# A change to a kernel

A Trainium2 kernel in raw Bass. Each change is traced through the code before it is run; then its result is given, and at the end why.

## The inputs

From the reference program:

~~~python
D_MODEL = 1024
BATCH = 1
SEQ = 512
DEPTH = 1
D_MIX = D_MODEL
M_HEADS = 4
M_HEAD_DIM = 128
D_MLSTM = M_HEADS * M_HEAD_DIM
D_GMLP = D_MIX - D_MLSTM
G_GROUPS = 4
G_DIM = D_GMLP // G_GROUPS
CHUNK = 128
CONV_K = 4
N_EXPERTS = 32
TOP_K = 4
D_FF = D_MODEL
SWIGLU_LIMIT = 7.0
SWIGLU_ALPHA = 1.702
MOE_BLOCK = 128
EPS = 1e-6
PROJ_SIZES = (D_MLSTM, D_MLSTM, D_MLSTM, D_MLSTM, M_HEADS, M_HEADS, D_GMLP, D_GMLP)
D_PROJ = sum(PROJ_SIZES)
kernel_name = "hybrid_mlstm_gmlp_moe"
_drawn_inputs = setup_inputs
def setup_inputs(seed: int = 0) -> dict:
    key = jax.random.key(seed)
    ks = jax.random.split(key, 24)
    nrm = lambda k, shape, s: jax.random.normal(k, shape, jnp.float32) * s
    L = DEPTH
    return {
        "x": nrm(ks[0], (BATCH, SEQ, D_MODEL), 1.0),
        "norm1_gain": 1.0 + nrm(ks[1], (L, D_MODEL), 0.05),
        "w_in": nrm(ks[2], (L, D_MODEL, D_PROJ), D_MODEL ** -0.5),
        "conv_qk": nrm(ks[3], (L, CONV_K, 2 * D_MLSTM), CONV_K ** -0.5),
        "b_igate": nrm(ks[4], (L, M_HEADS), 0.1),
        "b_fgate": jnp.linspace(3.0, 6.0, M_HEADS, dtype=jnp.float32)[None] + nrm(ks[5], (L, M_HEADS), 0.1),
        "mlstm_norm_gain": 1.0 + nrm(ks[6], (L, M_HEADS, M_HEAD_DIM), 0.05),
        "gmlp_ln_gain": 1.0 + nrm(ks[7], (L, D_GMLP), 0.05),
        "w_spatial": nrm(ks[8], (L, G_GROUPS, CHUNK, CHUNK), CHUNK ** -0.5),
        "b_spatial": 1.0 + nrm(ks[9], (L, G_GROUPS, CHUNK), 0.1),
        "gmlp_out_gain": 1.0 + nrm(ks[10], (L, D_GMLP), 0.05),
        "w_out": nrm(ks[11], (L, D_MIX, D_MODEL), D_MIX ** -0.5),
        "norm2_gain": 1.0 + nrm(ks[12], (L, D_MODEL), 0.05),
        "w_router": nrm(ks[13], (L, D_MODEL, N_EXPERTS), D_MODEL ** -0.5),
        "b_router": nrm(ks[14], (L, N_EXPERTS), 0.01),
        "w_up": nrm(ks[15], (L, N_EXPERTS, D_MODEL, 2 * D_FF), D_MODEL ** -0.5),
        "b_up": nrm(ks[16], (L, N_EXPERTS, 2 * D_FF), 0.02),
        "w_down": nrm(ks[17], (L, N_EXPERTS, D_FF, D_MODEL), D_FF ** -0.5),
        "b_down": nrm(ks[18], (L, N_EXPERTS, D_MODEL), 0.02),
        "final_gain": 1.0 + nrm(ks[19], (D_MODEL,), 0.05),
    }
def setup_inputs(seed=0):
    import zlib
    import numpy as np
    out = dict(_drawn_inputs(seed))
    spreads = {}
    factors = {'b_igate': 64.0, 'b_up': 6.246, 'b_down': 7.218}
    for name, (base, spread) in spreads.items():
        noise = np.random.default_rng([zlib.crc32(name.encode()), seed]).standard_normal(out[name].shape)
        drawn = base * np.exp(spread * noise) if base else spread * noise
        out[name] = __import__('jax').numpy.asarray(drawn.astype(out[name].dtype))
    for name, factor in factors.items():
        out[name] = (out[name] * factor).astype(out[name].dtype)
    return out
~~~

## The kernel

This version passes the check below. Parts that the changes do not touch are left out, as marked.

~~~python
import concourse.bass as bass
from concourse import mybir
from contextlib import ExitStack
f32 = mybir.dt.float32
f16 = mybir.dt.float16
i32 = mybir.dt.int32
u32 = mybir.dt.uint32
ALU = mybir.AluOpType
ACT = mybir.ActivationFunctionType
AXX = mybir.AxisListType.X
P = 128
T = 512
D = 1024
NT = T // P
NK = D // P
H = 4
HD = 128
DH = H * HD
NE = 32
TOPK = 4
BT = 32
NBMAX = T * TOPK // BT + NE
NROW = (T + BT) * H
QC = D // H
LIMIT = 7.0
ALPHA = 1.702
EPS = 1e-6
BIG = 3.0e38
def hybrid_layer(nc, x, norm1_gain, w_in, conv_qk, b_igate, b_fgate, mlstm_norm_gain, gmlp_ln_gain,
# ... lines 30 to 32 left out
    with ctx:
        def sb(name, shape, dt=f32):
            return ctx.enter_context(nc.sbuf_tensor(name, shape, dt))
        def sem(name):
            return ctx.enter_context(nc.semaphore(name))
        def sems(name, n):
            return [sem(f"{name}{i}") for i in range(n)]
        hres = nc.dram_tensor("hres", (NROW, QC), f32, kind="Internal").ap()
        hsrow = nc.dram_tensor("hsrow", (NROW, QC), f32, kind="Internal").ap()
        WSZ = 24576
        W = [sb("W0", [P, WSZ]), sb("W1", [P, WSZ])]
        UPH = NK * 2 * 512
        def up(par):
            return W[par][:, 0:2 * UPH].rearrange("p (k g h c) -> p k g h c", k=NK, g=2, h=2)
        def down(par):
            return W[par][:, 2 * UPH:3 * UPH].rearrange("p (k n) -> p k n", k=NK)
        ident = sb("ident", [P, P])
        n2g = sb("n2g", [P, NK])
        idx_tab = sb("idx_tab", [P, NBMAX], u32)
        gate_tab = sb("gate_tab", [P, NBMAX + 1])
        base_tab = sb("base_tab", [P, NE + 2], i32)
        idx_g = sb("idx_g", [P, 1], u32)
# ... lines 55 to 58 left out
        def m(n):
            off[0] += n
            return misc[:, off[0] - n:off[0]]
# ... lines 62 to 81 left out
        R = W[1]
        xnT = R[:, 0:4096].rearrange("p (k t) -> p k t", k=NK)
        HT = R[:, 0:2048].rearrange("p (b k t) -> p b k t", b=2, k=NK)
        HS = R[:, 2048:4096].rearrange("p (b n) -> p b n", b=2)
        qkpre = R[:, 4096:8216].rearrange("p (f t) -> p f t", f=8)
        WT = R[:, 4096:6144].rearrange("p (c n) -> p c n", c=NT)
        kw = R[:, 6144:7680].rearrange("p (c n) -> p c n", c=3)
        logits = misc[:, 1024:1152].rearrange("p (c n) -> p c n", c=NT)
        qkT = R[:, 8216:12312].rearrange("p (f t) -> p f t", f=8)
        osig = R[:, 12312:14360].rearrange("p (c n) -> p c n", c=NT)
        sigtmp = R[:, 12312:13336].rearrange("p (b n) -> p b n", b=2)
        ug = R[:, 14360:16408].rearrange("p (c n) -> p c n", c=NT)
        vg = R[:, 16408:18456].rearrange("p (c n) -> p c n", c=NT)
        G = R[:, 18456:24576]
        xin = G[:, 0:4096].rearrange("p (c n) -> p c n", c=NT)
        cm = [G[0:H, 768 * i:768 * (i + 1)].rearrange("p (c t) -> p c t", c=NT) for i in range(2)]
        Q = G[0:H, 1536:3584].rearrange("p (q c t) -> p q c t", q=4, c=NT)
        bT = G[0:H, 3584:4096].rearrange("p (c t) -> p c t", c=NT)
        mp = G[0:H, 4096:4101]
        Ml = G[0:H, 4104:4108]
        AT = G[:, 0:1024].rearrange("p (b n) -> p b n", b=2)
        ND = G[:, 1024:1540].rearrange("p (h d) -> p h d", h=H)
        Cst = G[:, 1540:2056].rearrange("p (h d) -> p h d", h=H)
        hnT = G[:, 2572:4620].rearrange("p (b k t) -> p b k t", b=2, k=NK)
        negM = G[0:H, 4620:5132].rearrange("p (c t) -> p c t", c=NT)
        wr = G[:, 5136:5392].rearrange("p (k n) -> p k n", k=NK)
        rb = G[:, 5392:5424]
        wg = G[:, 5424:5488].rearrange("p (k n) -> p k n", k=NK)
        sel = G[0:H, 5608:6120].rearrange("p (h t) -> p h t", h=H)
        grp = [W[0][:, 4096 * i:4096 * (i + 1)].rearrange("p (k n) -> p k n", k=NK) for i in range(6)]
        QG, KG, VG, VGG, UG, OG = 4, 5, 0, 1, 2, 3
        wo = W[0][:, 2 * UPH:3 * UPH].rearrange("p (k n) -> p k n", k=NK)
        S = W[0][:, UPH:2 * UPH]
        xres = S[:, 0:4096].rearrange("p (c n) -> p c n", c=NT)
        hcat = S[:, 4096:8192].rearrange("p (c n) -> p c n", c=NT)
        vsqj = G[:, 2056:2568]
        sq1k = misc[:, 0:1024]
        wsp_src = ug[:, 0, :].rearrange("p (g s) -> p g s", g=H)
        rows_src = ug[0:60, 1, 0:P]
        st_f = W[0][:, 9216:9220]
        off[0] = 8216
        def r(n):
            off[0] += n
            return R[:, off[0] - n:off[0]]
        v8 = r(32).rearrange("p (c n) -> p c n", c=NT)
        i8 = r(32).bitcast(u32).rearrange("p (c n) -> p c n", c=NT)
        idxf = r(16).rearrange("p (c k) -> p c k", c=NT)
        gate = r(16).rearrange("p (c k) -> p c k", c=NT)
        gsum = r(4)
        grec = r(4)
        OH = r(512).rearrange("p (c k e) -> p c k e", c=NT, k=TOPK)
        OHD = r(512).rearrange("p (c k e) -> p c k e", c=NT, k=TOPK)
        Mk = r(128).rearrange("p (c e) -> p c e", c=NT)
        pos = r(128).rearrange("p (c e) -> p c e", c=NT)
        iota_i = r(96).bitcast(i32)
        iota_f = r(96)
        tokm_i = r(4).bitcast(i32)
        tokm = r(4)
        part_i = r(4).bitcast(i32)
        partf = r(4)
        ones = r(128)
        stri = r(128)
        tre = r(36)
        cnt = r(8)
        cnt_i = cnt.bitcast(i32)
        nbb = r(128)
        bbs = r(36)
        dest = r(16)
        lo, hi = r(16), r(16)
        Mk16 = r(64).bitcast(f16).rearrange("p (c e) -> p c e", c=NT)
        ones16, stri16 = r(64).bitcast(f16), r(64).bitcast(f16)
        iota16 = r(48).bitcast(f16)
        lo16, hi16 = r(8).bitcast(f16), r(8).bitcast(f16)
        U16 = r(256).bitcast(f16).rearrange("p (a t) -> p a t", a=16)
        UT16 = r(256).bitcast(f16).rearrange("p (a t) -> p a t", a=16)
        G16 = r(768).bitcast(f16).rearrange("p (a g) -> p a g", a=16)
        Ug = r(512).rearrange("p (a t) -> p a t", a=16)
        G32 = r(1536).rearrange("p (a g) -> p a g", a=16)
        rowf = r(96)
        zrow = r(256)
        B = [ctx.enter_context(nc.psum_tensor(f"B{i}", [P, 512], f32)) for i in range(8)]
        s_tile = sems("s_tile", NT)
        s_gb, s_gtab = sem("s_gb"), sem("s_gtab")
        s_rows, s_wg, s_small, s_late = sem("s_rows"), sem("s_wg"), sem("s_small"), sem("s_late")
        s_grp = sems("s_grp", 6)
        s_wo, s_xres = sem("s_wo"), sem("s_xres")
        s_const = sem("s_const")
        s_xsq, s_xs, s_xT, s_xTe = sem("s_xsq"), sem("s_xs"), sem("s_xT"), sem("s_xTe")
        s_rT, s_rTe = sem("s_rT"), sem("s_rTe")
        s_gates, s_gneg, s_gln, s_lf = sem("s_gates"), sem("s_gneg"), sem("s_gln"), sem("s_lf")
        s_btok, s_rtok, s_rbT, s_q, s_tq, s_tqe = (sem("s_btok"), sem("s_rtok"), sem("s_rbT"), sem("s_q"),
                                                  sem("s_tq"), sem("s_tqe"))
        s_proj, s_pev = sem("s_proj"), sem("s_pev")
        s_conv, s_sig, s_qk = sem("s_conv"), sem("s_sig"), sem("s_qk")
        s_vnm, s_vsq, s_vh = sem("s_vnm"), sem("s_vsq"), sem("s_vh")
        s_wspT, s_wspe, s_wspm = sem("s_wspT"), sem("s_wspe"), sem("s_wspm")
        s_sp, s_hg, s_hsq, s_hgr = sem("s_sp"), sem("s_hg"), sem("s_hsq"), sem("s_hgr")
        s_nm, s_s, s_k = sem("s_nm"), sem("s_s"), sem("s_k")
        s_at, s_e, s_wt, s_kw = sem("s_at"), sem("s_e"), sem("s_wt"), sem("s_kw")
        s_p, s_nd = sem("s_p"), sem("s_nd")
        s_xc, s_lsq, s_hm = sem("s_xc"), sem("s_lsq"), sem("s_hm")
        s_hT, s_hTe, s_out, s_h, s_h2, s_hs = (sem("s_hT"), sem("s_hTe"), sem("s_out"), sem("s_h"), sem("s_h2"),
                                              sem("s_hs"))
        s_nT, s_nTe, s_lg, s_lge = sem("s_nT"), sem("s_nTe"), sem("s_lg"), sem("s_lge")
        s_rowst = sems("s_rowst", NT)
        s_trash = sem("s_trash")
        s_z = sem("s_z")
        s_rc, s_v8, s_ex = sem("s_rc"), sem("s_v8"), sem("s_ex")
        s_mk, s_cnt, s_nbb, s_bb, s_ug, s_tabs, s_tab = (sem("s_mk"), sem("s_cnt"), sem("s_nbb"), sem("s_bb"),
                                                                sem("s_ug"), sem("s_tabs"), sem("s_tab"))
        s_w = [[sems(f"s_w{par}_{third}_", 4) for third in range(3)] for par in range(2)]
        s_bias = sems("s_bias", 2)
        s_bz, s_bc = sem("s_bz"), sem("s_bc")
        m_xg, m_xp, m_xT = sem("m_xg"), sem("m_xp"), sem("m_xT")
        m_u = sems("m_u", 2)
        m_z, m_gl, m_sg, m_lc, m_t, m_act, m_A, m_aT = (sem(n) for n in ("m_z", "m_gl", "m_sg", "m_lc", "m_t", "m_act",
                                                                        "m_A", "m_aT"))
        m_y, m_yb, m_ys, m_sc, m_is, m_ig = sem("m_y"), sem("m_yb"), sem("m_ys"), sem("m_sc"), sem("m_is"), sem("m_ig")
        m_sd = sem("m_sd")
        f_sq, f_out = sem("f_sq"), sem("f_out")
        f_ready, f_y, f_r = sem("f_ready"), sem("f_y"), sem("f_r")
        s_xr, s_vr, s_hsr, s_lr, s_hr = sem("s_xr"), sem("s_vr"), sem("s_hsr"), sem("s_lr"), sem("s_hr")
        ch = {n: sem(f"chain_{n}") for n in ("dve", "pool", "act")}
        def chained(eng, name):
            n = [0]
            def link(ins):
                n[0] += 1
                ins.then_inc(ch[name], 1)
                eng.wait_ge(ch[name], n[0])
            return link
        def wcols(c0):
            return w_in[0, :, c0:c0 + 512].rearrange("(k p) n -> p k n", p=P)
        def load_up(eng, par, half_k, e, part):
            k = NPART * half_k + part
            src = w_up[0, e].rearrange("e (k p) n -> (e p) k n", p=P)
            eng.dma_start(W[par][:, 2048 * k:2048 * (k + 1)], src[:, k]).then_inc(s_w[par][half_k][part], 16)
        def load_down(eng, par, e, part):
            ks = slice(2 * part, 2 * part + 2)
            src = w_down[0, e].rearrange("e (k p) n -> (e p) k n", p=P)
            eng.dma_start(down(par)[:, ks, :], src[:, ks]).then_inc(s_w[par][2][part], 16)
        NPART = 4
        AHEAD = 3
        def load_all(eng, par, h_or_down, e):
            for part in range(NPART):
                load_down(eng, par, e, part) if h_or_down == 2 else load_up(eng, par, h_or_down, e, part)
        def load_bias(eng, par, e):
            up = b_up[0, e].rearrange("e (a j c) -> (e j) a c", j=H, c=128)
            dn = b_down[0, e].rearrange("e (j c) -> (e j) c", j=H)
            eng.dma_start(bias_up[par][0:P:BT, :].rearrange("p (a c) -> p a c", c=128), up).then_inc(s_bias[par], 16)
            eng.dma_start(bias_dn[par][0:P:BT, :], dn).then_inc(s_bias[par], 16)
        NBIAS = 2 * 16
        block = ctx.enter_context(nc.Block())
        @block.sync
        def _(sp):
# ... lines 236 to 251 left out
            def load_parts(par, third, parts):
                e = slice(par, par + 1)
                for part in parts:
                    load_down(sp, par, e, part) if third == 2 else load_up(sp, par, third, e, part)
# ... lines 256 to 287 left out
            with sp.Fori(1, NE // 2) as i:
                for par in range(2):
                    e = bass.ts(2 * i + par, 1)
                    done = sp.value_load(base_tab[0:1, bass.ts(2 * i + (par - 1), 1)], min_val=1, max_val=NBMAX - 1)
                    for n in range(3 * NPART):
                        third, part = divmod(n, NPART)
# ... lines 294 to 305 left out
                        load_down(sp, par, e, part) if third == 2 else load_up(sp, par, third, e, part)
            done = sp.value_load(base_tab[0:1, NE - 1:NE], min_val=1, max_val=NBMAX - 1)
            sp.wait_ge(m_y, done)
            sp.nop(nofuse=True)
            sp.dma_start(W[0][:, 4096:5120], final_gain.rearrange("(a n) -> a n", a=1).broadcast_to([P, D]))\
                .then_inc(s_late, 16)
            sp.wait_ge(f_ready, 1)
# ... lines 313 to 321 left out
        def _(pool):
# ... lines 323 to 336 left out
            def rstd(col, n, done):
                link(pool.tensor_scalar(col, col, 1.0 / n, EPS, ALU.mult, ALU.add))
                pool.tensor_tensor(col, col, half[:, 0:col.shape[1]], ALU.pow).then_inc(done, 1)
# ... lines 340 to 346 left out
            def heads(c):
                pool.wait_ge(s_lsq, H * (c + 1))
                rstd(st[:, 24:28], HD, s_lr)
            def gate_in(c):
                pool.wait_ge(s_vsq, c + 1)
                rstd(st[:, 16 + c:17 + c], DH, s_vr)
            def gate_out(c):
                pool.wait_ge(s_hsq, c + 1)
                rstd(st[:, 20 + c:21 + c], DH, s_hsr)
# ... lines 356 to 361 left out
            pool.memset(misc[:, BIAS0:BIAS0 + 2 * (512 + QC)], 0.0).then_inc(s_bz, 1)
            pool.iota(iota_i, pattern=[[1, NBMAX]], base=0, channel_multiplier=0).then_inc(s_rc, 1)
            pool.iota(tokm_i, pattern=[[P, NT]], base=-T, channel_multiplier=1).then_inc(s_rc, 1)
            pool.iota(part_i[:, 0:1], pattern=[[0, 1]], base=0, channel_multiplier=1).then_inc(s_rc, 1)
# ... lines 366 to 384 left out
            pool.wait_ge(s_tab, 1)
            total = pool.value_load(base_tab[0:1, NE:NE + 1], min_val=NE, max_val=NBMAX - 1)
            def gather(g):
                pool.tensor_copy(idx_g[:], idx_tab[:, bass.ts(g, 1)]).then_inc(m_ig, 1)
                pool.wait_ge(m_ig, g + 1)
                pool.nop(nofuse=True)
                pool.indirect_dma_start(out=xg, out_offset=None, in_=hsrow,
                                        in_offset=bass.IndirectOffsetOnAxis(ap=idx_g[:, 0:1], axis=0))\
                    .then_inc(m_xg, 16)
            def scatter(g):
                pool.tensor_copy(idx_s[:], idx_tab[:, bass.ts(g, 1)]).then_inc(m_is, 1)
                pool.wait_ge(m_is, g + 1)
                pool.wait_ge(m_ys, g + 1)
                pool.nop(nofuse=True)
                pool.indirect_dma_start(out=hres, out_offset=bass.IndirectOffsetOnAxis(ap=idx_s[:, 0:1], axis=0),
                                        in_=ysb, in_offset=None, compute_op=ALU.add).then_inc(m_sc, 16)
# ... lines 401 to 406 left out
            with pool.Fori(2, total) as g:
# ... lines 408 to 412 left out
                scatter(g - 1)
            final = pool.value_load(base_tab[0:1, NE + 1:NE + 2], min_val=NE - 1, max_val=NBMAX - 2)
            pool.wait_ge(m_sc, 16 * final)
            pool.nop(nofuse=True)
# ... lines 417 to 426 left out
        def _(act):
            link = chained(act, "act")
            act.dma_start(wg, w_in[0, :, 2048:2056].rearrange("(k p) n -> p k n", p=P)).then_inc(s_wg, 16)
            act.dma_start(bg[:, 0:4], b_igate.broadcast_to([P, H])).then_inc(s_gb, 16)
            act.dma_start(bg[:, 4:8], b_fgate.broadcast_to([P, H])).then_inc(s_gb, 16)
            for c in range(NT):
                act.wait_ge(s_tile[c], 16)
                act.activation(qkT[:, 2 * c:2 * c + 2, :], xin[:, c, :].rearrange("p (a n) -> p a n", a=2), ACT.Square,
                               accum_out=st[:, c:c + 1]).then_inc(s_xsq, 1)
            act.dma_start(lng, gmlp_ln_gain.broadcast_to([P, DH])).then_inc(s_small, 16)
            act.dma_start(rb, b_router.broadcast_to([P, NE])).then_inc(s_small, 16)
            act.dma_start(wr, w_router[0].rearrange("(k p) n -> p k n", p=P)).then_inc(s_late, 16)
            act.dma_start(wsp_src, w_spatial[0].rearrange("g t s -> t g s")).then_inc(s_late, 16)
# ... lines 440 to 462 left out
            def sigmoid_o(c):
                act.wait_ge(s_proj, 13 + c)
                act.activation(osig[:, c, :], B[c % 2][:], ACT.Sigmoid).then_inc(s_pev, 1)
            def gelu_vg(c):
                act.wait_ge(s_proj, 17 + 2 * c)
                act.activation(vg[:, c, :], B[0][:], ACT.Gelu_apprx_tanh, accum_out=st[:, 8 + c:9 + c])\
                    .then_inc(s_pev, 1)
            def gelu_u(c):
                act.wait_ge(s_proj, 18 + 2 * c)
                act.activation(ug[:, c, :], B[1][:], ACT.Gelu_apprx_tanh).then_inc(s_pev, 1)
            def after_squares():
                if squares[0]:
                    act.wait_ge(*squares[0])
            squares = [None]
            def squares_vg(c):
                act.wait_ge(s_vnm, c + 1)
                after_squares()
                act.activation(vsqj, vg[:, c, :], ACT.Square, bias=st[:, 12 + c:13 + c],
                               accum_out=st[:, 16 + c:17 + c]).then_inc(s_vsq, 1)
                squares[0] = (s_vsq, c + 1)
            def squares_gating(c):
                act.wait_ge(s_hg, c + 1)
                after_squares()
                act.activation(vsqj, hcat[:, c, DH:D], ACT.Square, accum_out=st[:, 20 + c:21 + c]).then_inc(s_hsq, 1)
                squares[0] = (s_hsq, c + 1)
            def exps(c):
                act.wait_ge(s_at, c + 1)
                act.activation(AT[:, c % 2, :], AT[:, c % 2, :], ACT.Exp).then_inc(s_e, 1)
                if c < NT - 1:
                    act.wait_ge(s_k, c + 1)
                    for h in range(H):
                        act.activation(kw[:, c, HD * h:HD * (h + 1)], B[4][:, HD * h:HD * (h + 1)], ACT.Copy,
                                       scale=tq[:, 1, c, h:h + 1]).then_inc(s_kw, 1)
            def squares_heads(c):
                act.wait_ge(s_xc, c + 1)
                after_squares()
                for h in range(H):
                    act.activation(vsqj[:, HD * h:HD * (h + 1)], hcat[:, c, HD * h:HD * (h + 1)], ACT.Square,
                                   accum_out=st[:, 24 + h:25 + h]).then_inc(s_lsq, 1)
                squares[0] = (s_lsq, H * (c + 1))
            def squares_h(c):
                act.wait_ge(s_h, 2 * (c + 1))
                if c >= 1:
                    act.wait_ge(s_h2, c)
                act.activation(sq1k, xres[:, c, :], ACT.Square, accum_out=st[:, 40 + c:41 + c]).then_inc(s_h2, 1)
# ... lines 508 to 516 left out
            act.wait_ge(s_v8, 1)
            act.activation(gate, gate, ACT.Exp).then_inc(s_ex, 1)
            act.wait_ge(s_tab, 1)
            total = act.value_load(base_tab[0:1, NE:NE + 1], min_val=NE, max_val=NBMAX - 1)
            with act.Fori(0, total) as g:
                act.wait_ge(m_gl, g + 1)
# ... lines 523 to 528 left out
        def _(dve):
            link = chained(dve, "dve")
            V = nc.vector
            V.memset(qkpre[:, :, 0:3], 0.0)
            link(V.memset(vaug[:, :, :, HD:HD + 1], 1.0))
            def x_norm(c):
                dve.wait_ge(s_xr, c + 1)
                V.tensor_scalar(xin[:, c, :], xin[:, c, :], st[:, c:c + 1], None, ALU.mult).then_inc(s_xs, 1)
            x_norm(0)
            for c in range(NT):
# ... lines 539 to 545 left out
                for hf in range(2):
                    i = 2 * c + hf
                    dve.wait_ge(s_xT, i + 1)
                    V.tensor_tensor(xnT[:, 4 * hf:4 * hf + 4, P * c:P * (c + 1)],
                                    B[6 + hf][:].rearrange("p (k t) -> p k t", k=4),
                                    rowsT[:, 4 * hf:4 * hf + 4].unsqueeze(2).broadcast_to([P, 4, P]), ALU.mult)\
                        .then_inc(s_xTe, 1)
            dve.wait_ge(s_gates, 1)
            dve.wait_ge(s_gb, 32)
            link(V.tensor_tensor(gf, B[4][:, 0:32].rearrange("p (c n) -> p c n", c=NT),
                                 bg.unsqueeze(1).broadcast_to([P, NT, 8]), ALU.add))
            link(V.tensor_scalar(gtmp, gf[:, :, 4:8], -1.0, None, ALU.mult))
            V.tensor_tensor(gtmp, gtmp, gf[:, :, 4:8], ALU.min).then_inc(s_gneg, 1)
# ... lines 559 to 561 left out
            def conv(f):
                dve.wait_ge(s_pev, f + 1)
                for j in range(4):
                    w = rowsT[:, 24 + 8 * j + f:25 + 8 * j + f]
                    if j == 0:
                        ins = V.tensor_scalar(qkT[:, f, :], qkpre[:, f, 0:T], w, None, ALU.mult)
                    else:
                        ins = V.scalar_tensor_tensor(qkT[:, f, :], qkpre[:, f, j:j + T], w, qkT[:, f, :],
                                                     ALU.mult, ALU.add)
                    if j < 3:
                        link(ins)
                ins.then_inc(s_conv, 1)
            def silu(f):
                dve.wait_ge(s_sig, f + 1)
                V.scalar_tensor_tensor(qkT[:, f, :], qkT[:, f, :], 1.0 if f < 4 else HD ** -0.5,
                                       sigtmp[:, f % 2, :], ALU.mult, ALU.mult).then_inc(s_qk, 1)
            def gates_rows():
# ... lines 579 to 590 left out
                for c in range(NT):
                    link(V.tensor_tensor(Ml[:, c:c + 1], mp[:, c:c + 1], cm[a][:, c, 191:192], ALU.max))
                    link(V.tensor_tensor(mp[:, c + 1:c + 2], Ml[:, c:c + 1], bT[:, c, P - 1:P], ALU.add))
                mpb = mp[:, 0:NT].unsqueeze(2).broadcast_to([H, NT, P])
                Mlb = Ml[:, :].unsqueeze(2).broadcast_to([H, NT, P])
                link(V.tensor_tensor(negM, cm[a][:, :, 64:192], mpb, ALU.max))
                link(V.tensor_scalar(negM, negM, -1.0, None, ALU.mult))
# ... lines 598 to 616 left out
            def vg_mean(c):
                dve.wait_ge(s_pev, 17 + 2 * c)
                V.tensor_scalar(st[:, 12 + c:13 + c], st[:, 8 + c:9 + c], -1.0 / DH, None, ALU.mult).then_inc(s_vnm, 1)
            def vg_norm(c):
                dve.wait_ge(s_vr, c + 1)
                link(V.tensor_scalar(vg[:, c, :], vg[:, c, :], st[:, 12 + c:13 + c], st[:, 16 + c:17 + c],
                                     ALU.add, ALU.mult))
                V.tensor_tensor(vg[:, c, :], vg[:, c, :], lng, ALU.mult).then_inc(s_vh, 1)
            def gating(c):
                dve.wait_ge(s_sp, c + 1)
                dve.wait_ge(s_pev, 18 + 2 * c)
                for g in range(H):
                    ins = V.scalar_tensor_tensor(hcat[:, c, DH + P * g:DH + P * (g + 1)], B[7][:, P * g:P * (g + 1)],
                                                 rowsT[:, 56 + g:57 + g], ug[:, c, P * g:P * (g + 1)], ALU.add, ALU.mult)
                ins.then_inc(s_hg, 1)
            def gating_norm(c):
                dve.wait_ge(s_hsr, c + 1)
                V.tensor_scalar(hcat[:, c, DH:D], hcat[:, c, DH:D], st[:, 20 + c:21 + c], None, ALU.mult)\
                    .then_inc(s_hgr, 1)
            def exponents(c):
                dve.wait_ge(s_nm, c + 1)
                if c >= 2:
                    dve.wait_ge(s_wt, c - 1)
                for h in range(H):
                    ins = V.scalar_tensor_tensor(AT[:, c % 2, P * h:P * (h + 1)], B[2][:, P * h:P * (h + 1)],
                                                 rtok[:, H * c + h:H * c + h + 1], maskneg, ALU.add, ALU.add)
                ins.then_inc(s_at, 1)
            def weights(c):
                dve.wait_ge(s_e, c + 1)
                dve.wait_ge(s_s, c + 1)
                V.tensor_tensor(WT[:, c, :], AT[:, c % 2, :], B[3][:], ALU.mult).then_inc(s_wt, 1)
# ... lines 648 to 663 left out
            def heads_norm(c):
                den, neg = st[:, 28:32], st[:, 32:36]
                hc = hcat[:, c, 0:DH].rearrange("p (h d) -> p h d", h=H)
                link(V.scalar_tensor_tensor(den, ND[:, :, HD], -1.0, ND[:, :, HD], ALU.mult, ALU.max))
                link(V.tensor_tensor(den, den, tq[:, 3, c, :], ALU.max))
                link(V.reciprocal(den, den))
                link(V.tensor_tensor(hc, ND[:, :, 0:HD], den.unsqueeze(2).broadcast_to([P, H, HD]), ALU.mult))
                link(V.tensor_reduce(neg, hc, AXX, ALU.add))
                link(V.tensor_scalar(neg, neg, -1.0 / HD, None, ALU.mult))
                V.tensor_tensor(hc, hc, neg.unsqueeze(2).broadcast_to([P, H, HD]), ALU.add).then_inc(s_xc, 1)
                dve.wait_ge(s_xc, c + 1)
            def heads_gate(c):
                dve.wait_ge(s_lr, c + 1)
                for h in range(H):
                    s = slice(HD * h, HD * (h + 1))
                    ins = V.scalar_tensor_tensor(hcat[:, c, s], hcat[:, c, s], st[:, 24 + h:25 + h], osig[:, c, s],
                                                 ALU.mult, ALU.mult)
                ins.then_inc(s_hm, 1)
            def cat_evac(c):
                for hf in range(2):
                    dve.wait_ge(s_hT, 2 * c + hf + 1)
                    V.tensor_tensor(HT[:, c % 2, 4 * hf:4 * hf + 4, :], B[2 + hf][:].rearrange("p (k t) -> p k t", k=4),
                                    rowsT[:, 8 + 4 * hf:12 + 4 * hf].unsqueeze(2).broadcast_to([P, 4, P]), ALU.mult)\
                        .then_inc(s_hTe, 1)
            def residual(c, n):
                dve.wait_ge(s_out, 2 * c + n + 1)
                if c == 0 and n == 0:
                    dve.wait_ge(s_xres, 16 * NT)
                s = slice(512 * n, 512 * (n + 1))
                V.tensor_tensor(xres[:, c, s], B[n][:], xres[:, c, s], ALU.add).then_inc(s_h, 1)
            def second_norm(c):
                dve.wait_ge(s_hr, c + 1)
                if c >= 2:
                    dve.wait_ge(s_rowst[c - 2], 32)
                V.tensor_scalar(HS[:, c % 2, :], xres[:, c, :], st[:, 40 + c:41 + c], None, ALU.mult).then_inc(s_hs, 1)
            def norm_evac(c):
                for hf in range(2):
                    dve.wait_ge(s_nT, 2 * c + hf + 1)
                    V.tensor_tensor(hnT[:, c % 2, 4 * hf:4 * hf + 4, :], B[4 + hf][:].rearrange("p (k t) -> p k t", k=4),
                                    n2g[:, 4 * hf:4 * hf + 4].unsqueeze(2).broadcast_to([P, 4, P]), ALU.mult)\
                        .then_inc(s_nTe, 1)
            def top_experts(c):
# ... lines 706 to 711 left out
                link(V.max_index(i8[:, c, :], v8[:, c, :], logits[:, c, :]))
                link(V.tensor_copy(idxf[:, c, :], i8[:, c, 0:TOPK]))
                link(V.tensor_tensor(OH[:, c], iota_f[:, 0:NE].unsqueeze(1).broadcast_to([P, TOPK, NE]),
                                     idxf[:, c, :].unsqueeze(2).broadcast_to([P, TOPK, NE]), ALU.is_equal))
                link(V.tensor_reduce(Mk[:, c, :], OH[:, c].rearrange("p k e -> p e k"), AXX, ALU.add))
                V.tensor_copy(Mk16[:, c, :], Mk[:, c, :]).then_inc(s_mk, 1)
            def heads(c):
                numerators(c)
                heads_norm(c)
            for c in range(NT):
                exponents(c)
                weights(c)
            dve.wait_ge(s_tqe, 1)
            for step, c in ((heads, 0), (vg_mean, 0), (heads_gate, 0), (heads, 1), (heads_gate, 1), (vg_norm, 0),
                            (heads, 2), (vg_mean, 1), (heads_gate, 2), (heads, 3), (vg_norm, 1), (heads_gate, 3),
                            (vg_mean, 2), (gating, 0), (vg_norm, 2), (gating, 1), (gating_norm, 0), (vg_mean, 3),
                            (gating, 2), (vg_norm, 3), (gating_norm, 1), (gating, 3), (gating_norm, 2),
                            (gating_norm, 3), (cat_evac, 0), (cat_evac, 1)):
                step(c)
            for c in range(NT):
                residual(c, 0)
                if c >= 1:
                    norm_evac(c - 1)
                    top_experts(c - 1)
                residual(c, 1)
                if c + 2 < NT:
                    cat_evac(c + 2)
                if c == NT - 1:
                    norm_evac(c)
                second_norm(c)
                if c == 0:
                    dve.wait_ge(s_rc, 8)
                    V.tensor_copy(iota_f, iota_i)
                    V.tensor_copy(iota16, iota_i)
                    V.tensor_copy(tokm, tokm_i)
                    V.tensor_scalar(part_i[:, 1:2], part_i[:, 0:1], 5, None, ALU.logical_shift_right)
                    link(V.tensor_scalar(part_i[:, 2:3], part_i[:, 0:1], 31, None, ALU.bitwise_and))
                    link(V.tensor_copy(partf[:, 1:3], part_i[:, 1:3]))
                    link(V.tensor_scalar(partf[:, 3:4], partf[:, 1:2], float(T * H), None, ALU.add))
            top_experts(NT - 1)
            V.tensor_tensor(gate, v8[:, :, 0:TOPK], v8[:, :, 0:1].broadcast_to([P, NT, TOPK]), ALU.subtract)\
                .then_inc(s_v8, 1)
            dve.wait_ge(s_cnt, 1)
            link(V.tensor_scalar(cnt_i[0:NE, 1:2], B[0][0:NE, 0:1], float(BT - 1), None, ALU.add))
            link(V.tensor_scalar(cnt_i[0:NE, 2:3], cnt_i[0:NE, 1:2], 5, None, ALU.logical_shift_right))
            link(V.tensor_scalar(cnt[0:NE, 4:5], cnt_i[0:NE, 2:3], 1.0, None, ALU.max))
            V.tensor_scalar(nbb[0:NE, :], ones[0:NE, :], cnt[0:NE, 4:5], None, ALU.mult).then_inc(s_nbb, 1)
            dve.wait_ge(s_bb, 1)
            link(V.tensor_scalar(bbs[:, 0:NE + 1], B[1][:, 0:NE + 1], 1.0, None, ALU.mult))
            link(V.scalar_tensor_tensor(pos, bbs[:, 0:NE].unsqueeze(1).broadcast_to([P, NT, NE]), float(BT),
                                        B[2][:, 0:128].rearrange("p (c e) -> p c e", c=NT), ALU.mult, ALU.add))
            link(V.tensor_tensor(OHD, OH, pos.unsqueeze(2).broadcast_to([P, NT, TOPK, NE]), ALU.mult))
            link(V.tensor_reduce(dest, OHD, AXX, ALU.add))
            desti = lo.bitcast(i32)
            link(V.tensor_copy(desti, dest))
            hii = hi.bitcast(i32)
            link(V.tensor_scalar(hii, desti, 5, None, ALU.logical_shift_right))
            link(V.tensor_scalar(desti, desti, 31, None, ALU.bitwise_and))
            V.tensor_copy(hi16, hii)
            link(V.tensor_copy(lo16, desti))
            slots = iota16[:, 0:BT].unsqueeze(1).broadcast_to([P, 16, BT])
            blocks = iota16.unsqueeze(1).broadcast_to([P, 16, NBMAX])
            lo_b, hi_b = lo16.unsqueeze(2).broadcast_to([P, 16, BT]), hi16.unsqueeze(2).broadcast_to([P, 16, NBMAX])
            link(V.tensor_tensor(U16, slots, lo_b, ALU.is_equal))
            V.tensor_tensor(UT16.rearrange("p (c k) t -> p c k t", c=NT), U16.rearrange("p (c k) t -> p c k t", c=NT),
                            tokm.unsqueeze(2).unsqueeze(3).broadcast_to([P, NT, TOPK, BT]), ALU.mult)
            V.tensor_tensor(G16, blocks, hi_b, ALU.is_equal).then_inc(s_ug, 1)
            dve.wait_ge(s_ex, 1)
            link(V.tensor_reduce(gsum, gate, AXX, ALU.add))
            link(V.reciprocal(grec, gsum))
            link(V.tensor_tensor(gate, gate, grec.unsqueeze(2).broadcast_to([P, NT, TOPK]), ALU.mult))
            link(V.tensor_tensor(Ug.rearrange("p (c k) t -> p c k t", c=NT), U16.rearrange("p (c k) t -> p c k t", c=NT),
                                 gate.unsqueeze(3).broadcast_to([P, NT, TOPK, BT]), ALU.mult))
            link(V.tensor_scalar(bbs[:, NE + 1:NE + 2], bbs[:, NE:NE + 1], -1.0, None, ALU.add))
            link(V.tensor_copy(base_tab[:], bbs[:, 0:NE + 2]))
            dve.wait_ge(s_tabs, 1)
            link(V.tensor_scalar(rowf, B[3][:, 0:NBMAX], 0.0, partf[:, 2:3], ALU.is_equal, ALU.mult))
            link(V.scalar_tensor_tensor(rowf, rowf, 1.0, B[3][:, 0:NBMAX], ALU.mult, ALU.add))
            link(V.tensor_scalar(rowf, rowf, float(H), partf[:, 3:4], ALU.mult, ALU.add))
            V.tensor_copy(idx_tab[:], rowf).then_inc(s_tab, 1)
            V.tensor_tensor(G32, blocks, hi_b, ALU.is_equal).then_inc(s_ug, 1)
            dve.wait_ge(s_tabs, 2)
            V.tensor_copy(gate_tab[:, 1:NBMAX + 1], B[7][:, 0:NBMAX]).then_inc(s_gtab, 1)
            dve.wait_ge(s_gtab, 1)
            def block_front(g, par):
                glu, lin = z[:, 0:256], z[:, 256:512]
                dve.wait_ge(m_u[1], g + 1)
                V.tensor_tensor(z, B[0][:], bias_up[par], ALU.add).then_inc(m_z, 1)
                dve.wait_ge(m_z, g + 1)
                V.tensor_scalar(glu, glu, LIMIT, None, ALU.min).then_inc(m_gl, 1)
                V.tensor_scalar(lin, lin, LIMIT, -LIMIT, ALU.min, ALU.max).then_inc(m_lc, 1)
                dve.wait_ge(m_lc, g + 1)
                V.scalar_tensor_tensor(lin, lin, 1.0, glu, ALU.add, ALU.mult).then_inc(m_t, 1)
                dve.wait_ge(m_t, g + 1)
                dve.wait_ge(m_sg, g + 1)
                V.tensor_tensor(lin, lin, sg, ALU.mult).then_inc(m_act, 1)
                x_evac(g + 1)
            def block_out(g, par):
                dve.wait_ge(m_y, g)
                dve.wait_ge(m_is, g)
                V.tensor_tensor(ysb, B[5][:, 0:QC], bias_dn[par], ALU.add).then_inc(m_yb, 1)
                dve.wait_ge(m_yb, g)
                V.tensor_scalar(ysb, ysb, gate_tab[:, bass.ts(g, 1)], None, ALU.mult).then_inc(m_ys, 1)
            def act_evac(g):
                dve.wait_ge(m_A, g + 1)
                V.tensor_copy(aT, B[3][:, 0:256]).then_inc(m_aT, 1)
            def x_evac(g):
                dve.wait_ge(m_xp, g + 1)
                V.tensor_tensor(xT.rearrange("p (h j t) -> p h j t", h=2, j=H), B[2][:, 0:256].rearrange("p (h j t) -> p h j t", h=2, j=H),
                                n2g[:].rearrange("p (j h) -> p h j", h=2).unsqueeze(3).broadcast_to([P, 2, H, BT]), ALU.mult)\
                    .then_inc(m_xT, 1)
            dve.wait_ge(s_tab, 1)
            x_evac(0)
            def expert(par, i, first, last):
                dve.wait_ge(s_bias[par], NBIAS * i + NBIAS)
                dve.nop(nofuse=True)
                V.stream_shuffle(bias_all[par], bias_all[par], [0] * BT).then_inc(s_bc, 1)
                dve.wait_ge(s_bc, 2 * i + (par + 1))
                dve.nop(nofuse=True)
                lead = not isinstance(first, int)
                block_front(first, par)
                if lead:
                    block_out(first, 1 - par)
                act_evac(first)
                with dve.If_lt(dve.to_reg(first + 1), dve.to_reg(last)):
                    with dve.Fori(first + 1, last) as g:
                        block_front(g, par)
                        block_out(g, par)
                        act_evac(g)
            def base(e):
                return dve.value_load(base_tab[0:1, bass.ts(e, 1)], min_val=1, max_val=NBMAX - 1)
            expert(0, 0, 0, base(1))
            expert(1, 0, base(1), base(2))
            with dve.Fori(1, NE // 2) as i:
                for par in range(2):
                    expert(par, i, base(2 * i + par), base(2 * i + par + 1))
            block_out(dve.value_load(base_tab[0:1, NE:NE + 1], min_val=NE, max_val=NBMAX - 1), 1)
            dve.wait_ge(s_late, 48)
            for c in range(NT):
                dve.wait_ge(f_r, c + 1)
                tile = W[0][:, D * c:D * (c + 1)]
                V.scalar_tensor_tensor(tile, tile, st_f[:, c:c + 1], W[0][:, 4096:5120], ALU.mult, ALU.mult)\
                    .then_inc(f_y, 1)
        @block.tensor
        def _(pe):
            mm = nc.tensor.matmul
            def project(n, lhs, rhs, slot):
                pe.wait_ge(s_grp[slot], 16)
                if n >= 2:
                    pe.wait_ge(s_pev, n - 1)
                for k in range(NK):
                    ins = mm(B[n % 2][:], lhs(k), rhs(k), start=(k == 0), stop=(k == NK - 1))
                ins.then_inc(s_proj, 1)
            def tokens(n, c, slot):
                project(n, lambda k: xnT[:, k, P * c:P * (c + 1)], lambda k: grp[slot][:, k, :], slot)
# ... lines 867 to 880 left out
            for c in range(NT):
                for k in range(NK):
                    ins = mm(B[4][:, 8 * c:8 * (c + 1)], xnT[:, k, P * c:P * (c + 1)], wg[:, k, :],
                             start=(k == 0), stop=(k == NK - 1))
            ins.then_inc(s_gates, 1)
            for f in range(8):
                slot, col = (QG, KG)[f // 4], 128 * (f % 4)
                project(f, lambda k: grp[slot][:, k, col:col + 128], lambda k: xnT[:, k, :], slot)
                if f == 1:
                    pe.wait_ge(s_lf, 1)
                    pe.wait_ge(s_const, 4)
                    mm(B[5][:, 0:16], tri, lf, start=True, stop=True).then_inc(s_btok, 1)
                if f == 3:
                    pe.wait_ge(s_rtok, 1)
                    for c in range(NT):
                        mm(B[5][0:H, P * c:P * (c + 1)], rtok[:, H * c:H * (c + 1)], ident[:], start=True, stop=True)
                        ins = mm(B[4][0:H, P * c:P * (c + 1)], lf[:, H * c:H * (c + 1)], tri, start=True, stop=True)
                    ins.then_inc(s_rbT, 1)
            for c in range(NT):
                tokens(8 + c, c, VG)
            pe.wait_ge(s_q, 1)
            for q in range(4):
                for c in range(NT):
                    o = 16 * q + 4 * c
                    ins = mm(B[5][:, o:o + 4], Q[:, q, c, :], ident[0:H, 0:H], start=True, stop=True)
            ins.then_inc(s_tq, 1)
            pe.wait_ge(s_late, 32)
# ... lines 908 to 910 left out
            def spatial(c):
                pe.wait_ge(s_vh, c + 1)
                pe.wait_ge(*((s_hg, c) if c >= 1 else (s_wspm, 1)))
                for g in range(H):
                    ins = mm(B[7][:, P * g:P * (g + 1)], wspT[:, P * g:P * (g + 1)], vg[:, c, P * g:P * (g + 1)],
                             start=True, stop=True)
                ins.then_inc(s_sp, 1)
            def chunk_products(c):
# ... lines 919 to 921 left out
                for h in range(H):
                    ins = mm(B[2][:, P * h:P * (h + 1)], sel[:, h, :], negM[:, c, :], start=True, stop=True)
                ins.then_inc(s_nm, 1)
                if c >= 1:
                    pe.wait_ge(s_wt, c)
                for h in range(H):
                    ins = mm(B[3][:, P * h:P * (h + 1)], qkT[:, H + h, t], qkT[:, h, t], start=True, stop=True)
                ins.then_inc(s_s, 1)
                if c < NT - 1:
# ... lines 931 to 934 left out
            def chunk_heads(c):
# ... lines 936 to 938 left out
                for h in range(H):
# ... lines 940 to 942 left out
                    b = B[5 + h % 2]
                    ins = mm(b[:, 0:129], WT[:, c, P * h:P * (h + 1)], vaug[:, c, h, :], start=True, stop=True)
                    if c >= 1:
                        ins = mm(b[:, 129:258], qkT[:, h, P * c:P * (c + 1)], Cst[:, h, :], start=True, stop=True)
                    if c < NT - 1:
                        ins = mm(b[:, 258:387], kw[:, c, HD * h:HD * (h + 1)], vaug[:, c, h, :], start=True, stop=True)
                    ins.then_inc(s_p, 1)
            def cat(c):
                pe.wait_ge(s_hm, c + 1)
                pe.wait_ge(s_hgr, c + 1)
                if c >= 1:
                    pe.wait_ge(s_hTe, 2 * c)
                for hf in range(2):
                    for k in range(4):
                        ins = nc.tensor.transpose(B[2 + hf][:, P * k:P * (k + 1)],
                                                  hcat[:, c, P * (4 * hf + k):P * (4 * hf + k + 1)], ident[:])
                    ins.then_inc(s_hT, 1)
            def project_out(c):
                pe.wait_ge(s_hTe, 2 * c + 2)
                for n in range(2):
                    if c >= 1:
                        pe.wait_ge(s_h, 2 * (c - 1) + n + 1)
                    for k in range(NK):
                        ins = mm(B[n][:], HT[:, c % 2, k, :], wo[:, k, 512 * n:512 * (n + 1)],
                                 start=(k == 0), stop=(k == NK - 1))
                    ins.then_inc(s_out, 1)
                    if c >= 1 and n == 0:
                        router(c - 1)
            def router(c):
                if c >= 1:
                    pe.wait_ge(s_nTe, 2 * c)
                for hf in range(2):
                    pe.wait_ge(s_h, 2 * c + hf + 1)
                    for k in range(4):
                        ins = nc.tensor.transpose(B[4 + hf][:, P * k:P * (k + 1)],
                                                  xres[:, c, P * (4 * hf + k):P * (4 * hf + k + 1)], ident[:])
                    ins.then_inc(s_nT, 1)
                if c >= 1:
                    pe.wait_ge(s_lge, c)
                for k in range(NK):
                    if k % 4 == 0:
                        pe.wait_ge(s_nTe, 2 * c + k // 4 + 1)
                    ins = mm(B[6][:, 0:NE], hnT[:, c % 2, k, :], wr[:, k, :], start=(k == 0), stop=(k == NK - 1))
                ins.then_inc(s_lg, 1)
            pe.wait_ge(s_qk, 8)
            for c in range(NT):
                tokens(12 + c, c, OG)
                chunk_products(c)
            for c in range(NT):
                tokens(16 + 2 * c, c, VGG)
                if c < 2:
                    chunk_heads(2 * c)
                else:
                    spatial(2 * (c - 2))
                tokens(17 + 2 * c, c, UG)
                if c < 2:
                    chunk_heads(2 * c + 1)
                else:
                    spatial(2 * (c - 2) + 1)
            pe.wait_ge(s_pev, 24)
            pe.wait_ge(s_wo, 16)
            cat(0)
            cat(1)
            for c in range(NT):
                project_out(c)
                if c + 2 < NT:
                    cat(c + 2)
            router(NT - 1)
            pe.wait_ge(s_rc, 8)
            pe.wait_ge(s_mk, NT)
            for c in range(NT):
                mm(B[0][0:NE, 0:1], Mk16[:, c, :], ones16[:, 0:1], start=(c == 0), stop=(c == NT - 1))
            for c in range(NT):
                for d in range(c + 1):
                    ins = mm(B[2][:, NE * c:NE * (c + 1)], stri16 if d == c else ones16, Mk16[:, d, :],
                             start=(d == 0), stop=(d == c))
            ins.then_inc(s_cnt, 1)
            pe.wait_ge(s_nbb, 1)
            mm(B[1][:, 0:NE + 1], nbb[0:NE, :], tre[0:NE, 0:NE + 1], start=True, stop=True).then_inc(s_bb, 1)
            pe.wait_ge(s_ug, 1)
            for a in range(NT * TOPK):
                for j in range(H):
                    ins = mm(B[3][BT * j:BT * (j + 1), 0:NBMAX], UT16[:, a, :], G16[:, a, :],
                             start=(a == 0), stop=(a == NT * TOPK - 1))
            ins.then_inc(s_tabs, 1)
            pe.wait_ge(s_ug, 2)
            for a in range(NT * TOPK):
                for j in range(H):
                    ins = mm(B[7][BT * j:BT * (j + 1), 0:NBMAX], Ug[:, a, :], G32[:, a, :],
                             start=(a == 0), stop=(a == NT * TOPK - 1))
            ins.then_inc(s_tabs, 1)
            def transpose_block(g):
                pe.wait_ge(m_xg, 16 * g + 16)
                for h in range(2):
                    ins = nc.tensor.transpose(B[2][:, P * h:P * (h + 1)], xg[:, P * h:P * (h + 1)], ident[:])
                ins.then_inc(m_xp, 1)
            def transpose_act(g):
                pe.wait_ge(m_act, g)
                for h in range(2):
                    ins = nc.tensor.transpose(B[3][:, P * h:P * (h + 1)], z[:, 256 + P * h:256 + P * (h + 1)], ident[:])
                ins.then_inc(m_A, 1)
            def block_up(g, par, before, loaded):
                pe.wait_ge(m_xT, g + 1)
                if before:
                    pe.wait_ge(m_z, g)
                for k in range(NK):
                    if loaded is not None:
                        pe.wait_ge(s_w[par][k // 4][k % 4], loaded)
                        pe.nop(nofuse=True)
                    if k == 2 and before:
                        transpose_act(g)
                    o = P * (k % 2) + BT * (k // 2)
                    for j in range(H):
                        ins = mm(B[0][BT * j:BT * (j + 1), :].rearrange("p (g h c) -> p g h c", g=2, h=2),
                                 xT[:, o:o + BT], up(par)[:, k, :, :, P * j:P * (j + 1)],
                                 start=(k == 0), stop=(k == NK - 1))
                    if k % 4 == 3:
                        ins.then_inc(m_u[k // 4], 1)
            def block_down(g, par, loaded, more):
                pe.wait_ge(m_aT, g)
                for part in range(NPART):
                    pe.wait_ge(s_w[par][2][part], loaded)
                for h in range(2):
                    if h == 1 and more:
                        transpose_block(g + 1)
                    for q in range(H):
                        for j in range(H):
                            ins = mm(B[5][BT * j:BT * (j + 1), 0:QC], aT[:, P * h + BT * q:P * h + BT * (q + 1)],
                                     down(par)[:, H * h + q, QC * j:QC * (j + 1)],
                                     start=(h == 0 and q == 0), stop=(h == 1 and q == H - 1))
                ins.then_inc(m_y, 1)
            def expert(par, i, first, last):
                lead = not isinstance(first, int)
                block_up(first, par, lead, 16 * i + 16)
                if lead:
                    block_down(first, 1 - par, 16 * i + 16 * par, True)
                else:
                    transpose_block(1)
                with pe.If_lt(pe.to_reg(first + 1), pe.to_reg(last)):
                    with pe.Fori(first + 1, last) as g:
                        block_up(g, par, True, None)
                        block_down(g, par, 16 * i + 16, True)
            def base(e):
                return pe.value_load(base_tab[0:1, bass.ts(e, 1)], min_val=1, max_val=NBMAX - 1)
            pe.wait_ge(s_tab, 1)
            transpose_block(0)
            expert(0, 0, 0, base(1))
            expert(1, 0, base(1), base(2))
            with pe.Fori(1, NE // 2) as i:
                for par in range(2):
                    expert(par, i, base(2 * i + par), base(2 * i + par + 1))
            total = pe.value_load(base_tab[0:1, NE:NE + 1], min_val=NE, max_val=NBMAX - 1)
            transpose_act(total)
            block_down(total, 1, 16 * (NE // 2), False)
_INS = ["x", "norm1_gain", "w_in", "conv_qk", "b_igate", "b_fgate", "mlstm_norm_gain", "gmlp_ln_gain",
        "w_spatial", "b_spatial", "gmlp_out_gain", "w_out", "norm2_gain", "w_router", "b_router",
        "w_up", "b_up", "w_down", "b_down", "final_gain"]
_OUTS = [((1, T, D), "float32")]
def kernel(**inputs):
    import numpy as _np
# ... lines 1103 to 1107 left out
    for name in _INS:
        a = _np.ascontiguousarray(inputs[name])
        arrays[f"in_{name}_dram"] = a
        args.append(nc.dram_tensor(f"in_{name}_dram", a.shape, _mybir.dt.from_np(a.dtype), kind="ExternalInput").ap())
    for i, (shape, dtype) in enumerate(_OUTS):
        dt = _mybir.dt.from_np(_np.dtype(dtype))
        args.append(nc.dram_tensor(f"out_{i}_dram", shape, dt, kind="ExternalOutput").ap())
# ... lines 1115 to 1118 left out
~~~

## The check

Each version is built for the chip and then run in the instruction-level simulator with its race detector on. The run must end, and the outputs must be finite and agree with the reference within bounds. A version can fail by a data race, a semaphore race, a deadlock, NaN or inf, wrong values, a read of memory that it has not written, or a refusal by the build. The simulator fills memory that was never written with NaN and refuses most reads of bytes that still belong to an earlier tile. The race detector takes semaphore waits and drains, with what follows from them, as order. Queue order serves between TensorE's matmuls and transposes, except in the row-tile case below; on another engine it does not order a compute instruction's write after an earlier compute instruction's read, whatever the distance. It also counts as data races, when nothing orders them, two engines on one PSUM bank and 32-partition quadrant, reads included; two matmuls from different row tiles of one tiling mode into one bank and quadrant; and two Pool instructions in which different Q7 cores both read or both write the same 16 partitions, the cores being counted from each operand's start partition. A wait on an engine's compute instruction covers its earlier compute instructions. Most reads of SBUF or PSUM bytes last written under another tensor's name are refused, padding included.

## Change 1, to the kernel above

~~~diff
--- before.py
+++ after.py
@@ -1021,15 +1021,13 @@
             mm(B[1][:, 0:NE + 1], nbb[0:NE, :], tre[0:NE, 0:NE + 1], start=True, stop=True).then_inc(s_bb, 1)
             pe.wait_ge(s_ug, 1)
             for a in range(NT * TOPK):
-                for j in range(H):
-                    ins = mm(B[3][BT * j:BT * (j + 1), 0:NBMAX], UT16[:, a, :], G16[:, a, :],
-                             start=(a == 0), stop=(a == NT * TOPK - 1))
+                ins = mm(B[3][:, 0:NBMAX], UT16[:, a, :].unsqueeze(1).broadcast_to([P, H, BT]), G16[:, a, :],
+                         start=(a == 0), stop=(a == NT * TOPK - 1))
             ins.then_inc(s_tabs, 1)
             pe.wait_ge(s_ug, 2)
             for a in range(NT * TOPK):
-                for j in range(H):
-                    ins = mm(B[7][BT * j:BT * (j + 1), 0:NBMAX], Ug[:, a, :], G32[:, a, :],
-                             start=(a == 0), stop=(a == NT * TOPK - 1))
+                ins = mm(B[7][:, 0:NBMAX], Ug[:, a, :].unsqueeze(1).broadcast_to([P, H, BT]), G32[:, a, :],
+                         start=(a == 0), stop=(a == NT * TOPK - 1))
             ins.then_inc(s_tabs, 1)
             def transpose_block(g):
                 pe.wait_ge(m_xg, 16 * g + 16)
~~~

### Trace

1. Hunk, first loop: the four matmuls per `a` into `B[3][BT * j:BT * (j + 1), 0:NBMAX]` become one into `B[3][:, 0:NBMAX]`, with stationary operand `UT16[:, a, :].unsqueeze(1).broadcast_to([P, H, BT])`. Second loop: the same for `B[7]`, with `Ug` and `G32`. Semaphores `s_ug` and `s_tabs` keep their lines; one `then_inc(s_tabs, 1)` follows each loop. No buffer is added.

2. Shapes. P=128, BT=32, NBMAX = 512*4/32+32 = 96, H=4. `UT16[:, a, :]` is [128, 32] fp16; `unsqueeze(1)` gives [128, 1, 32], broadcast to [128, 4, 32]: steps 0 and 1 along the partition, 128 columns. The moving operand `G16[:, a, :]` is [128, 96]. The output is [128, 96] fp32, 384 bytes of a 2 KiB bank. The contraction is over 128 partitions on both sides. Column m = 32j+t of the stationary operand is UT16[:, a, t], so output row 32j+t equals the old output of column tile j, row t.

3. Is a three-dimensional stationary operand with a zero step legal? The Trainium skill's SBUF page describes an operand as one start address plus step/count pairs, with partitions from dim 0 alone; here dim 0 steps one row and the later steps are 0 and 1, both inside the row. The kernel's `block_up` already passes a multi-dimensional moving operand, `up(par)[:, k, :, :, P * j:P * (j + 1)]`, and a multi-dimensional output. For weights, the TensorE page constrains fast weight load to a column step from -1,023 to 1,024, compiler-chosen for 128 non-fp32 columns: its four chunks of 32 columns assume a step between chunks of 32*step. The UT16 operand has 128 columns in fp16, exactly that count, yet its chunks all start at the same address.

4. Does that chunking make a refusal or wrong data? The page gives the step between chunks for a uniform column step; it does not state how a two-dimensional weight pattern is split. A pattern [0,4],[1,32] names its 128 elements unambiguously, and each chunk of 32 is one unit-step run. The simulator executes instructions, whose meaning is the named elements. Nothing printed makes this illegal; it remains the one legality risk. `Ug` is fp32 and outside fast weight load.

5. Does the builder check the stationary shape against the output? Free size of lhsT is 4*32 = 128, equal to output partitions 128; moving free size 96 equals output free size 96. If the builder read the stationary column count from one dimension alone, it would find 4 or 32, but no line shows such a reading, and the unflattened operand holds 128 per partition.

6. Accumulation. At a=0 `start=True` clears the bits of bank 3 over all four quadrants and overwrites 96 columns; a=1..14 add; a=15 has `stop=True`. Formerly four quadrants were each cleared by their own start. The sums are the same 16 addends in the same order. For idx: UT16 holds token minus 512, at most 512 in magnitude, exact in fp16; G16 is 0 or 1. Unchanged values.

7. Who last used banks 3 and 7? B[3] was read by `cat_evac` and earlier by `weights`; B[7] by `gating`. The PE waits `s_ug` >= 1, whose increment by DVE on `G16` follows all of those reads in DVE program order, and a wait on an engine's compute instruction covers its earlier compute instructions. Writing four quadrants by one instruction touches the same bytes the four did. Bank 7 waits `s_ug` 2, later still.

8. Readers. DVE waits `s_tabs` 1, then reads `B[3][:, 0:NBMAX]` several times: row t + 32j identical for all j, then `partf[:, 3:4]` adds part>>5 + 2048 for the quarter. `s_tabs` 2 releases `B[7]`. The increment rides the a=15 matmul, the last of its group, and matmuls complete in program order, so the count reaches 1 and 2 as before.

9. Operand readiness. `UT16` is written by an unlinked `V.tensor_tensor` before the `G16` instruction that increments `s_ug`; that wait covers it. `Ug` precedes via `link`, then `G32` raises `s_ug` to 2. All bytes of each slice for a=0, 7, 15 are written: offsets 0, 224, 480 of 512.

10. Tile position: 128x128 at (0,0) replaces (0, 32j) column tiles; both use all 128 rows, so there is no row-tile conflict with the neighbouring `B[1]` matmul from `nbb[0:NE]` (K=32, another bank). `transpose_block(0)` next writes B[2], whose `pos` read precedes `s_tab`.

11. Values, order and counts are preserved. The riskiest new access is the zero-step weight pattern in `UT16[:, a, :].unsqueeze(1).broadcast_to([P, H, BT])`; its 128 named columns match `B[3][:, 0:NBMAX]`. The forecast is a pass, with a residual chance of a build refusal over that pattern.

Verdict before the run: it passes the check (chance of passing: 85 in 100).

### Result

The version was refused by the build.

~~~text
AssertionError: matmul: the stationary operand (lhsT) lowers to [[49152, 128], [0, 4], [1, 32]], which must be a [K, M] pattern with exactly one free dimension (got 3 dims including the partition dim); slice or rearrange lhsT so its free dims merge (the compiler back end: "RHS AP can only have one free dimension")
  line 1113, in kernel: hybrid_layer(nc, *args)
  line 855, in hybrid_layer: @block.tensor
  line 1024, in _: ins = mm(B[3][:, 0:NBMAX], UT16[:, a, :].unsqueeze(1).broadcast_to([P, H, BT]), G16[:, a, :],
~~~

## Trying a fix

The message says that the `lhsT` at line 1024 lowers to [[49152, 128], [0, 4], [1, 32]], while the builder allows one free dimension. `UT16[:, a, :].unsqueeze(1).broadcast_to([P, H, BT])` has steps 0 and 1, which cannot merge. The `B[7]` line repeats the slip with `Ug`. To keep one matmul per `a`, the repair stores 128 unit-step columns per `a`: 1024 words for `UT16`, 2048 for `Ug`. `OH` and `OHD` are dead after `dest` and hold exactly 1024; `Mk` and `pos` can hold `U16`. `Ug` can cover `Mk16`, `ones16`, `stri16` and `G16` once `s_tabs` is 1. The scratch then ends at column 14320, below 14336, where the k=7 weights of `up(1)` begin. This keeps one matmul per `a` in both loops.

~~~diff
--- before.py
+++ after.py
@@ -132,6 +132,8 @@
         OH = r(512).rearrange("p (c k e) -> p c k e", c=NT, k=TOPK)
         OHD = r(512).rearrange("p (c k e) -> p c k e", c=NT, k=TOPK)
+        UT16 = R[:, off[0] - 1024:off[0]].bitcast(f16).rearrange("p (a t) -> p a t", a=16)
         Mk = r(128).rearrange("p (c e) -> p c e", c=NT)
         pos = r(128).rearrange("p (c e) -> p c e", c=NT)
+        U16 = R[:, off[0] - 256:off[0]].bitcast(f16).rearrange("p (a t) -> p a t", a=16)
         iota_i = r(96).bitcast(i32)
         iota_f = r(96)
@@ -149,12 +151,11 @@
         dest = r(16)
         lo, hi = r(16), r(16)
+        iota16 = r(48).bitcast(f16)
+        lo16, hi16 = r(8).bitcast(f16), r(8).bitcast(f16)
         Mk16 = r(64).bitcast(f16).rearrange("p (c e) -> p c e", c=NT)
         ones16, stri16 = r(64).bitcast(f16), r(64).bitcast(f16)
-        iota16 = r(48).bitcast(f16)
-        lo16, hi16 = r(8).bitcast(f16), r(8).bitcast(f16)
-        U16 = r(256).bitcast(f16).rearrange("p (a t) -> p a t", a=16)
-        UT16 = r(256).bitcast(f16).rearrange("p (a t) -> p a t", a=16)
         G16 = r(768).bitcast(f16).rearrange("p (a g) -> p a g", a=16)
-        Ug = r(512).rearrange("p (a t) -> p a t", a=16)
+        off[0] += 2048 - 192 - 768
+        Ug = R[:, off[0] - 2048:off[0]].rearrange("p (a t) -> p a t", a=16)
         G32 = r(1536).rearrange("p (a g) -> p a g", a=16)
         rowf = r(96)
@@ -774,6 +775,8 @@
             lo_b, hi_b = lo16.unsqueeze(2).broadcast_to([P, 16, BT]), hi16.unsqueeze(2).broadcast_to([P, 16, NBMAX])
             link(V.tensor_tensor(U16, slots, lo_b, ALU.is_equal))
-            V.tensor_tensor(UT16.rearrange("p (c k) t -> p c k t", c=NT), U16.rearrange("p (c k) t -> p c k t", c=NT),
-                            tokm.unsqueeze(2).unsqueeze(3).broadcast_to([P, NT, TOPK, BT]), ALU.mult)
+            for j in range(H):
+                V.tensor_tensor(UT16[:, :, BT * j:BT * (j + 1)].rearrange("p (c k) t -> p c k t", c=NT),
+                                U16.rearrange("p (c k) t -> p c k t", c=NT),
+                                tokm.unsqueeze(2).unsqueeze(3).broadcast_to([P, NT, TOPK, BT]), ALU.mult)
             V.tensor_tensor(G16, blocks, hi_b, ALU.is_equal).then_inc(s_ug, 1)
             dve.wait_ge(s_ex, 1)
@@ -781,9 +784,11 @@
             link(V.reciprocal(grec, gsum))
             link(V.tensor_tensor(gate, gate, grec.unsqueeze(2).broadcast_to([P, NT, TOPK]), ALU.mult))
-            link(V.tensor_tensor(Ug.rearrange("p (c k) t -> p c k t", c=NT), U16.rearrange("p (c k) t -> p c k t", c=NT),
-                                 gate.unsqueeze(3).broadcast_to([P, NT, TOPK, BT]), ALU.mult))
             link(V.tensor_scalar(bbs[:, NE + 1:NE + 2], bbs[:, NE:NE + 1], -1.0, None, ALU.add))
             link(V.tensor_copy(base_tab[:], bbs[:, 0:NE + 2]))
             dve.wait_ge(s_tabs, 1)
+            for j in range(H):
+                link(V.tensor_tensor(Ug[:, :, BT * j:BT * (j + 1)].rearrange("p (c k) t -> p c k t", c=NT),
+                                     U16.rearrange("p (c k) t -> p c k t", c=NT),
+                                     gate.unsqueeze(3).broadcast_to([P, NT, TOPK, BT]), ALU.mult))
             link(V.tensor_scalar(rowf, B[3][:, 0:NBMAX], 0.0, partf[:, 2:3], ALU.is_equal, ALU.mult))
             link(V.scalar_tensor_tensor(rowf, rowf, 1.0, B[3][:, 0:NBMAX], ALU.mult, ALU.add))
@@ -1022,10 +1027,10 @@
             pe.wait_ge(s_ug, 1)
             for a in range(NT * TOPK):
-                ins = mm(B[3][:, 0:NBMAX], UT16[:, a, :].unsqueeze(1).broadcast_to([P, H, BT]), G16[:, a, :],
+                ins = mm(B[3][:, 0:NBMAX], UT16[:, a, :], G16[:, a, :],
                          start=(a == 0), stop=(a == NT * TOPK - 1))
             ins.then_inc(s_tabs, 1)
             pe.wait_ge(s_ug, 2)
             for a in range(NT * TOPK):
-                ins = mm(B[7][:, 0:NBMAX], Ug[:, a, :].unsqueeze(1).broadcast_to([P, H, BT]), G32[:, a, :],
+                ins = mm(B[7][:, 0:NBMAX], Ug[:, a, :], G32[:, a, :],
                          start=(a == 0), stop=(a == NT * TOPK - 1))
             ins.then_inc(s_tabs, 1)
~~~

Each stationary slice now has one free dimension of 128 columns, so the refusal should go. `UT16` leaves its bytes by `s_tabs` 1, before the last read of `partf` in the same 2048-column weight part; the wide `Ug` stays in the two parts that the old `Ug` already held. Writing `Ug` after `s_tabs` 1 protects `G16` and adds no circular wait. The remaining risk is a left-out line that uses the moved scratch or loads weights earlier than inferred. Chance of passing: 83 in 100.

The patched version passed the check.

The run confirms that one free dimension per stationary slice ends the refusal and that the moved scratch passes; it was not run on a chip. The patch cures the fault for the check and keeps one matmul per `a` in both loops. The stored copies are needed only for that: going back to the loop over `j` would be a repair too. The patch gives up an overlap: the `Ug` writes, which came before `s_tab` in the kernel as well, now wait for `s_tabs` 1 and so can no longer run beside the matmuls into `B[3]`. That the weight loads spare the moved scratch was inferred, their lines being left out.

## Why change 1 failed

The rule comes from the build's message: the free dimensions of a stationary operand must merge into one. Two merge only where the outer step equals the inner count times the inner step, here 32, and a broadcast makes it 0. Before the change each matmul took the plain slice `UT16[:, a, :]` or `Ug[:, a, :]`, and the loop over `j` made the copies through its four outputs.

On a chip. The build refuses this version, so no program exists and nothing reaches a chip.

The trace in hindsight. Step 3 asked the right question and closed it on the wrong evidence. It wrote down steps 0 and 1 for the weights, then leaned on `up(par)[:, k, :, :, P * j:P * (j + 1)]`, a moving operand, and on the general operand layout; neither speaks for the stationary side. Step 4 called the pattern unambiguous and said nothing printed made it illegal, and step 5 checked the stationary operand by its size of 128 and set aside a limit to one dimension because no line showed it. All three took naming 128 elements to be enough.

The exact limit is not printed before the message, but the code hints at it: the printed matmuls and transposes of the passing kernel give a stationary slice with one free dimension, such as `xT[:, o:o + BT]`, while several dimensions appear only on moving operands and outputs. `block_up` also repeats four matmuls over `j` with the same `xT` slice. The patched version keeps to that form by storing the four copies in SBUF.

Step 10 says `B[1]` is another bank with K=32, which holds. The value and ordering steps 6 to 9 do not bear on the refusal.

To carry over. When a change hands a matmul a broadcast or reshaped stationary operand, lower it to step and count pairs and check that its free dimensions merge into one; a multi-dimensional moving operand elsewhere does not show that weights may have that form.
